# Transformer block: gated attention and pooling, routed experts, final normalisation

A Trainium2 kernel in raw Bass, and a series of changes to it. Each change is traced through the code, then its result is given.

The kernel runs one block over 1024 tokens: RMS normalisation, projections, 16 attention chunks beside windowed pooling, gating, an output product, a router over 16 experts, the expert products and a final normalisation. The sync engine streams weights and tokens, the tensor engine transposes and multiplies into eight PSUM banks, the scalar and vector engines evacuate and do elementwise work, and GPSIMD pools, stages attention operands and gathers and scatters expert rows. The projections split weights and activations into a high and a low part, `w_hi`/`w_lo` and `u_hi`/`u_lo`, and sum three products of them. SBUF is one arena in which tensors of different phases share bytes at fixed offsets. Ordering between engines is explicit, through counting semaphores incremented by the producing instruction and awaited by each consumer, with two-slot buffers indexed by `s`.

## The inputs

The reference program's inputs, by name, type and shape:

~~~text
x: float32 [1, 1024, 1024]
meta_tokens: float32 [16, 1024]
rel_bias: float32 [32, 8]
attn_norm_g: float32 [1, 1024]
w_in: float32 [1, 1024, 3328]
b_in: float32 [1, 3328]
sinks: float32 [1, 8]
pool_w: float32 [1, 4, 128, 128]
pool_scale: float32 [1, 512]
w_attn_out: float32 [1, 512, 1024]
w_pool_out: float32 [1, 512, 1024]
w_o: float32 [1, 1024, 1024]
ffn_norm_g: float32 [1, 1024]
w_router_group: float32 [1, 1024, 4]
b_router_group: float32 [1, 4]
w_router_expert: float32 [1, 1024, 16]
b_router_expert: float32 [1, 4, 4]
w_gate: float32 [1, 16, 1024, 256]
w_up: float32 [1, 16, 1024, 256]
w_down: float32 [1, 16, 256, 1024]
final_norm_g: float32 [1024]
~~~

## The kernel

This version passes the check below. Parts that the changes do not touch are left out, as marked.

~~~python
from contextlib import ExitStack
import numpy as np
import concourse.bass as bass
from concourse import mybir
from concourse.alu_op_type import AluOpType as ALU
ACT = mybir.ActivationFunctionType
AX = mybir.AxisListType
F32 = mybir.dt.float32
F32R = mybir.dt.float32r
I32 = mybir.dt.int32
ds = bass.ds
P = 128
D = 1024
KT = D // P
SEQ = 1024
TT = SEQ // P
HALF = 512
CHUNK = 64
NCH = SEQ // CHUNK
META = 16
PAD = CHUNK - META
STREAM = CHUNK + SEQ
UCOLS = META + SEQ
WIDE = (0, 352, 696, UCOLS)
NHEADS, NKV, HD = 8, 2, 64
NQT = NHEADS // NKV
KEYS = 2 * CHUNK + META
POOL_WINDOWS = (2, 4, 8, 16)
BUCKETS, MAX_DIST = 32, 128
REL0 = 3 * CHUNK + META - 1
RELS = 272
ZP, ZK, ZV, ZQ = 0, 4, 5, 6
NPROJ = 10
NGATE = 2 * KT
NBLK = NPROJ + NGATE + KT
NG, EPG = 4, 4
NE = NG * EPG
DE = 256
SLOT = 128
MAXT = 32
NPK = 2 * TT
NR = NG + NE
LAST_GROUPS = ((0, 1), (1, 3), (3, 5), (5, 7), (7, 8))
EPS = 1e-6
NEG = -1e30
C_ID, C_ROW, C_LT, C_ONE, C_U16 = 0, 128, 256, 384, 512
C_THR = 768
C_J = 802
C_TOK = 835
C_W4 = 843
C_DUMP = 847
NCONST = 848
G_A, G_B, G_PS, G_SINK, G_RB = 0, 8, 34, 38, 42
G_B2 = G_RB + NR
NPARAM = G_B2 + NGATE
def bc(ap, axis, n):
    ap = ap.unsqueeze(axis)
    shape = list(ap.shape)
    shape[axis] = n
    return ap.broadcast_to(shape)
def after(eng, sem, value):
    if isinstance(value, int) and value <= 0:
        return
    eng.wait_ge(sem, value)
def build(nc, A, out):
    ctx = ExitStack()
    with ctx:
        base = 16512
        ctx.enter_context(nc.sbuf_tensor("arena", [P, 53200], F32))
        def at(name, shape, dt, off):
            return nc.alloc_sbuf_tensor_at(name, shape, dt, offset=base + off)
        def sem(name):
            return ctx.enter_context(nc.semaphore(name))
# ... lines 74 to 79 left out
        u_hi = at("u_hi", [P, KT, UCOLS], F32R, U0)
        u_lo = at("u_lo", [P, KT, UCOLS], F32R, U0 + KT * UCOLS * 4)
        raw = at("raw", [P, 2, 1024], F32, W0)
        w_hi = at("w_hi", [P, 2, 1024], F32R, W0 + 8192)
        w_lo = at("w_lo", [P, 2, 1024], F32R, W0 + 16384)
        x_in = at("x_in", [P, TT, D], F32, O0)
        u_tok = at("u_tok", [P, 4, D], F32, Z0)
        meta_in = at("meta_in", [META, D], F32, Z0 + 16384)
        meta_u = at("meta_u", [META, D], F32, Z0 + 20480)
        junk = at("junk", [P, D], F32, Z0 + 24576)
        meta_g = at("meta_g", [P, KT, META], F32, Z0 + 28672)
        z = at("z", [P, NPROJ, STREAM], F32, Z0)
        bias = at("bias", [P, 3, NQT, KEYS], F32, T0)
        prob = at("prob", [P, 2, NQT, KEYS], F32, T0 + 6912)
        q_bd = at("q_bd", [P, 2, NQT, P], F32, T0 + 11520)
        v_sl = at("v_sl", [P, 2, P], F32, T0 + 15616)
        v_tok = at("v_tok", [P, 2, P], F32, T0 + 16640)
# ... lines 97 to 143 left out
        sg = at("sg", [P, 2, DE], F32, 65536)
        ha = at("ha", [P, 2, DE], F32, 67584)
        he = at("he", [P, 2, DE], F32, 69632)
        h_t = at("h_t", [P, 2, 2, P], F32, 71680)
        y_sb = at("y_sb", [P, 2, D], F32, 73728)
        y_g = at("y_g", [P, TT, 2, D], F32, O0)
        o_sb = at("o_sb", [P, 4, D], F32, 0)
        gfin = at("gfin", [P, D], F32, 16384)
        cst = at("cst", [P, NCONST], F32, C0)
        par = at("par", [P, NPARAM], F32, C0 + 18304)
        pool_w = at("pool_w", [P, NQT, P], F32, C0 + 3648)
        sig = at("sig", [P, 2, SEQ], F32, C0 + 5696)
        gffn = at("gffn", [P, D], F32, C0 + 13888)
        st = at("st", [P, 8, TT + 1], F32, C0 + 17984)
        negsink = at("negsink", [P, NQT], F32, C0 + 18272)
        gates = at("gates", [P, MAXT + 1], F32, C0 + 5696)
        idx = at("idx", [P, MAXT + 1], I32, C0 + 5696 + 160)
        dest = at("dest", [P, MAXT + 1], I32, C0 + 5696 + 768)
        texp_i = at("texp_i", [1, MAXT + 2], I32, C0 + 5696 + 384)
        idx_s = at("idx_s", [P, 2], I32, C0 + 5696 + 576)
        dest_s = at("dest_s", [P, 2], I32, C0 + 5696 + 608)
        spare = at("spare", [P, 4], F32, C0 + 5696 + 704)
        gatew = at("gatew", [P, NPK], F32, C0 + 5696 + 640)
        junk2 = at("junk2", [P, D], F32, C0 + 5696 + 1024)
        ident = cst[:, C_ID:C_ID + P]
        bank = [ctx.enter_context(nc.psum_tensor(f"bank{i}{i + 1}", [P, 2, HALF], F32)) for i in range(0, 8, 2)]
        def bk(i):
            return bank[i // 2][:, i % 2, :]
        rel_d = nc.dram_tensor("rel_scratch", (CHUNK, NHEADS, RELS), F32, kind="Internal")
        u2_d = nc.dram_tensor("u2_scratch", (SEQ, D), F32, kind="Internal")
        sig_d = nc.dram_tensor("sig_scratch", (NGATE, P, SEQ), F32, kind="Internal")
        y_d = nc.dram_tensor("y_scratch", (2 * SEQ + P, D), F32, kind="Internal")
        consts_in, rest_in, relw_in = sem("consts_in"), sem("rest_in"), sem("relw_in")
        x_loaded = [sem(f"x_loaded{i}") for i in range(TT)]
        meta_loaded = sem("meta_loaded")
        blk_loaded = [sem(f"blk_loaded{i}") for i in range(2)]
        blk_hi, blk_lo = sem("blk_hi"), sem("blk_lo")
        sumsq, ms_ready, rt_ready, rstd_ready = sem("sumsq"), sem("ms_ready"), sem("rt_ready"), sem("rstd_ready")
        chain = sem("chain")
# ... lines 183 to 209 left out
        gu_done, sg_ready, ha_ready, he_ready = sem("gu_done"), sem("sg_ready"), sem("ha_ready"), sem("he_ready")
        he_turned, ht_ready, down_done = sem("he_turned"), sem("ht_ready"), sem("down_done")
        y_a, y_b = sem("y_a"), sem("y_b")
        y_stored = [sem(f"y_stored{i}") for i in range(2)]
        yg_in = [sem(f"yg_in{i}") for i in range(TT)]
        gfin_in, h_sum, last_ss, out_ready = sem("gfin_in"), sem("h_sum"), sem("last_ss"), sem("out_ready")
        h_half = sem("h_half")
        out_stored = [sem(f"out_stored{i}") for i in range(4)]
        meta_ready = sem("meta_ready")
        meta_scaled = sem("meta_scaled")
        blended = sem("blended")
        negmax = sem("negmax")
        pool_chain = sem("pool_chain")
        gz_half_done, sig_half_ready = sem("gz_half_done"), sem("sig_half_ready")
        sig_stored = [sem(f"sig_stored{i}") for i in range(2)]
        sig_in, wo_in, wo_hi_ready, wo_lo_ready = sem("sig_in"), sem("wo_in"), sem("wo_hi_ready"), sem("wo_lo_ready")
        tiles_known, dest_copied = sem("tiles_known"), sem("dest_copied")
        spare_done = sem("spare_done")
        blk = ctx.enter_context(nc.Block())
        def pairs(eng, n, body):
            body(0, 0)
            body(1, 1)
            with eng.Fori(1, n // 2) as r:
                for s in range(2):
                    body(r * 2 + s, s)
        @blk.sync
        def _(sp):
            sp.dma_start(cst[:], A["consts"]).then_inc(consts_in, 16)
            for i in range(4):
                sp.dma_start(x_in[:, i, :], A["x"][i]).then_inc(x_loaded[i], 16)
            sp.dma_start(par[:], A["params"]).then_inc(consts_in, 16)
            for i in range(4, TT):
                sp.dma_start(x_in[:, i, :], A["x"][i]).then_inc(x_loaded[i], 16)
            sp.dma_start(meta_in[:], A["meta"]).then_inc(meta_loaded, 16)
            def load_block(src, m, s):
                after(sp, blk_hi, m - 1)
                after(sp, blk_lo, m - 1)
                sp.dma_start(raw[:, s, :], src).then_inc(blk_loaded[s], 16)
            load_block(A["w_seq"][0], 0, 0)
            load_block(A["w_seq"][1], 1, 1)
            sp.dma_start(rel_w[:], A["rel_bias"]).then_inc(relw_in, 16)
            sp.dma_start(rel_oh[:], A["rel_onehot"]).then_inc(relw_in, 16)
            sp.dma_start(pool_w[:], A["pool_w"]).then_inc(rest_in, 16)
            sp.dma_start(gffn[:], A["g_ffn"].partition_broadcast(P)).then_inc(rest_in, 16)
            sp.wait_ge(rel_copied, 1)
            sp.dma_start(rel_d.ap().rearrange("q h n -> h q n"), bc(rel_sb[:], 1, CHUNK)).then_inc(rel_stored, 16)
            sp.wait_ge(rel_stored, 16)
            for ver in range(3):
                for g in range(NKV):
                    rows = slice(64 * g, 64 * g + 64)
                    band0 = g * NQT * RELS + REL0 - CHUNK
                    sp.dma_start(bias[rows, ver, :, 0:2 * CHUNK],
                                 bass.AP(rel_d, band0, [[NHEADS * RELS - 1, CHUNK], [RELS, NQT], [1, 2 * CHUNK]])).then_inc(bias_in, 16)
                    meta0 = g * NQT * RELS + REL0 + PAD - CHUNK * (ver + 1)
                    sp.dma_start(bias[rows, ver, :, 2 * CHUNK:KEYS],
                                 bass.AP(rel_d, meta0, [[NHEADS * RELS - 1, CHUNK], [RELS, NQT], [1, META]])).then_inc(bias_in, 16)
            def load_blocks(a, b):
                with sp.Fori(a // 2, b // 2) as r:
                    for s in range(2):
                        load_block(A["w_seq"][ds(r * 2 + s, 1)].rearrange("o p n -> p (o n)"), r * 2 + s, s)
            load_blocks(2, NPROJ + NGATE + 2)
            sp.wait_ge(att_lo, NCH)
            sp.dma_start(wo_raw[:], A["w_o"].rearrange("k p n -> p k n")).then_inc(wo_in, 16)
            sp.dma_start(w_r[:], A["w_router"]).then_inc(rest_in, 16)
            load_blocks(NPROJ + NGATE + 2, NBLK)
            for i in range(TT):
# ... lines 276 to 279 left out
                sp.dma_start(raw[:, m % 2, :], A["x"][i]).then_inc(blk_loaded[m % 2], 16)
            sp.wait_ge(tiles_known, 1)
            more = sp.value_load(texp_i[0:1, MAXT:MAXT + 1], min_val=5, max_val=13) + 2
            def load_expert(j, s):
                e = sp.value_load(texp_i[0:1, ds(j, 1)], min_val=0, max_val=NE - 1)
                after(sp, gu_done, j - 1)
                sp.dma_start(w_gu[:, s, :, :], A["w_gu"][ds(e, 1)].rearrange("o p (k n) -> p (o k) n", k=KT)).then_inc(gu_in[s], 16)
                after(sp, down_done, j - 1)
                sp.dma_start(w_d[:, s, :, :], A["w_d"][ds(e, 1)].rearrange("o p (k n) -> p (o k) n", k=2)).then_inc(d_in[s], 16)
            load_expert(0, 0)
            load_expert(1, 1)
            with sp.Fori(1, more + 1) as r:
                for s in range(2):
                    load_expert(r * 2 + s, s)
            sp.wait_ge(down_done, more * 2 + 2)
            sp.dma_start(gfin[:], A["g_fin"].partition_broadcast(P)).then_inc(gfin_in, 16)
            for s in range(2):
                sp.wait_ge(y_stored[s], more * 16 + 16)
            for i in range(TT):
                sp.dma_start(y_g[:, i, :, :], y_d.ap()[0:2 * SEQ, :].rearrange("(c i p) n -> i p c n", c=2, i=TT)[i]).then_inc(yg_in[i], 16)
            for i in range(TT):
                sp.wait_ge(out_ready, i + 1)
                sp.dma_start(out[i], o_sb[:, i % 4, :]).then_inc(out_stored[i % 4], 16)
            for s in range(4):
                sp.wait_ge(out_stored[s], 16 * TT // 4)
        @blk.tensor
        def _(pe):
            mm = nc.tensor.matmul
            pe.wait_ge(consts_in, 32)
            n = 0
            for hf in range(2):
                for i in range(4):
                    pe.wait_ge(u_scaled, 4 * hf + i + 1)
                for k in range(KT):
                    after(pe, u_hi_ready, n - 1)
                    after(pe, u_lo_ready, n - 1)
                    for i in range(4):
                        last = nc.tensor.transpose(bk(n % 2)[:, i * P:(i + 1) * P], u_tok[:, i, k * P:(k + 1) * P], ident)
                    last.then_inc(u_turned, 1)
                    n += 1
            pe.wait_ge(meta_scaled, 1)
            for k in range(KT):
                last = nc.tensor.transpose(bk(2)[:, k * META:(k + 1) * META], meta_u[:, k * P:(k + 1) * P],
                                           cst[0:META, C_ID:C_ID + META])
            last.then_inc(u_turned, 1)
            pe.wait_ge(relw_in, 32)
            mm(bk(3)[0:NHEADS, 0:RELS], rel_w[:], rel_oh[:], start=True, stop=True).then_inc(rel_mm, 1)
            def product(dst, s, k, wk, cols, first, last_):
                hi, lo = wk
                wh, wl = w_hi[:, s, k * P:(k + 1) * P], w_lo[:, s, k * P:(k + 1) * P]
                mm(dst, wh, hi[:, cols], start=first, stop=False)
                mm(dst, wh, lo[:, cols], start=False, stop=False)
                return mm(dst, wl, hi[:, cols], start=False, stop=last_)
            pe.wait_ge(u_hi_ready, 17)
            pe.wait_ge(u_lo_ready, 17)
            pe.wait_ge(rel_copied, 1)
            def project(n, s):
# ... lines 337 to 363 left out
            def turn_probs(f, s):
                pe.wait_ge(probs, f + 1)
                after(pe, pt_ready, f)
                after(pe, ptm_ready, f)
                for t in range(NQT):
                    nc.tensor.transpose(bk(2)[:, t * P:(t + 1) * P], prob[:, s, t, 0:2 * CHUNK], ident)
                    last = nc.tensor.transpose(bk(3)[0:META, t * P:(t + 1) * P], prob[:, s, t, 2 * CHUNK:KEYS], ident)
                last.then_inc(p_turned, 1)
# ... lines 372 to 387 left out
            def att_step(f, s, next_=True):
                if next_:
                    scores(f + 1, 1 - s)
                gate_half(f, s, 0)
                turn_probs(f, s)
                gate_half(f, s, 1)
                attend(f, s)
# ... lines 395 to 445 left out
            def turn_u2(i):
                pe.wait_ge(u2_ready, i + 1)
                after(pe, u2t_ready, i)
                for k in range(KT):
                    last = nc.tensor.transpose(bk(4 + k // 4)[:, (k % 4) * P:(k % 4 + 1) * P], u2[:, i % 2, k * P:(k + 1) * P], ident)
                last.then_inc(u2_turned, 1)
            def route(i):
                pe.wait_ge(u2t_ready, i + 1)
                for k in range(KT):
                    last = mm(bk(6)[:, i * NR:(i + 1) * NR], u2_t[:, i % 2, k, :], w_r[:, k, :], start=k == 0, stop=k == KT - 1)
                last.then_inc(routed, 1)
# ... lines 457 to 473 left out
            def turn_x(j, s, r):
                pe.wait_ge(xg_in[s], r * 16 + 16)
                after(pe, xt_a, j)
                after(pe, xt_b, j)
                for k in range(KT):
                    last = nc.tensor.transpose(bk(k // 4)[:, (k % 4) * P:(k % 4 + 1) * P], xg[:, s, k * P:(k + 1) * P], ident)
                last.then_inc(x_turned, 1)
# ... lines 481 to 488 left out
            def turn_h(j, s):
                pe.wait_ge(he_ready, j + 1)
                after(pe, ht_ready, j)
                for k in range(2):
                    last = nc.tensor.transpose(bk(4)[:, k * P:(k + 1) * P], he[:, s, k * P:(k + 1) * P], ident)
                last.then_inc(he_turned, 1)
# ... lines 495 to 503 left out
            def expert_pair(r):
                for s in range(2):
                    j = r * 2 + s
                    first = isinstance(r, int) and j == 0
                    gate_up(j, s, r)
                    if not first:
                        turn_h(j - 1, 1 - s)
                    turn_x(j + 1, 1 - s, r + s)
                    if not first:
                        down(j - 1, 1 - s, r - 1 + s)
# ... lines 514 to 521 left out
        def _(act):
            fn = nc.scalar.activation
            def round_block(s, loads):
                act.wait_ge(blk_loaded[s], loads * 16)
                fn(w_hi[:, s, :], raw[:, s, :], ACT.Copy).then_inc(blk_hi, 1)
            for i in range(4):
                act.wait_ge(x_loaded[i], 16)
                after(act, sumsq, i)
                fn(junk[:], x_in[:, i, :], ACT.Square, accum_out=st[:, 0, i:i + 1]).then_inc(sumsq, 1)
            act.wait_ge(ms_ready, 1)
            fn(st[:, 2, 0:4], st[:, 1, 0:4], ACT.Sqrt).then_inc(rt_ready, 1)
            for i in range(4, TT):
                act.wait_ge(x_loaded[i], 16)
                act.wait_ge(sumsq, i)
                fn(junk[:], x_in[:, i, :], ACT.Square, accum_out=st[:, 0, i:i + 1]).then_inc(sumsq, 1)
            act.wait_ge(meta_loaded, 16)
            act.wait_ge(sumsq, TT)
            fn(junk[0:META, :], meta_in[:], ACT.Square, accum_out=st[0:META, 0, TT:TT + 1]).then_inc(sumsq, 1)
            act.wait_ge(ms_ready, 2)
            fn(st[:, 2, 4:TT], st[:, 1, 4:TT], ACT.Sqrt)
            fn(st[0:META, 2, TT:TT + 1], st[0:META, 1, TT:TT + 1], ACT.Sqrt).then_inc(rt_ready, 1)
            round_block(0, 1)
            round_block(1, 1)
            act.wait_ge(consts_in, 32)
            n = 0
            for hf in range(2):
                for k in range(KT):
                    act.wait_ge(u_turned, n + 1)
                    fn(u_hi[:, k, META + hf * HALF:META + (hf + 1) * HALF], bk(n % 2), ACT.Copy, scale=par[:, G_A + k:G_A + k + 1]).then_inc(u_hi_ready, 1)
                    n += 1
            act.wait_ge(meta_ready, 1)
            fn(u_hi[:, :, 0:META], meta_g[:], ACT.Copy).then_inc(u_hi_ready, 1)
            act.wait_ge(rel_mm, 1)
            fn(rel_sb[:], bk(3)[0:NHEADS, 0:RELS], ACT.Copy).then_inc(rel_copied, 1)
            act.wait_ge(zeroed, 1)
            def read_proj(n, s, loads):
# ... lines 558 to 569 left out
            act.wait_ge(vm_turned, 1)
            fn(v_meta[:], bk(5)[0:META, 0:P], ACT.Copy).then_inc(vm_ready, 1)
            def copy_v(f, s):
                act.wait_ge(v_turned, f + 1)
                after(act, attended, f - 1)
                fn(v_tok[:, s, :], bk(5)[:, 0:P], ACT.Copy).then_inc(v_copied, 1)
            def exponents(f, s):
                act.wait_ge(max_ready, f + 1)
                for t in range(NQT):
                    fn(prob[:, s, t, :], prob[:, s, t, :], ACT.Exp, bias=softs[:, s, 1, t:t + 1],
                       accum_out=softs[:, s, 3, t:t + 1])
                fn(softs[:, s, 4, :], softs[:, s, 2, :], ACT.Exp).then_inc(exps, 1)
            def keep_hi(f, s):
                act.wait_ge(attended, f + 1)
                o4 = bk(4).rearrange("p (t q) -> p t q", t=NQT)
                for g in range(NKV):
                    rows = slice(64 * g, 64 * g + 64)
                    last = fn(o_hi[rows, :, ds(f * CHUNK, CHUNK)], o4[rows, :, 64 * g:64 * g + 64], ACT.Copy)
                last.then_inc(att_hi, 1)
            def copy_pt(f, s):
                act.wait_ge(p_turned, f + 1)
                after(act, attended, f - 1)
                fn(p_t[:, s, :], bk(2), ACT.Copy).then_inc(pt_ready, 1)
            def sig_half(f, s, c, r):
                act.wait_ge(gz_half_done, f * 2 + (c + 1))
                if c == 0:
                    after(act, sig_stored[s], r * 16)
                fn(sig[:, s, c * HALF:(c + 1) * HALF], bk(6 + c), ACT.Sigmoid,
                   bias=par[:, ds(f + (G_B2 if c else G_B + NPROJ), 1)]).then_inc(sig_half_ready, 1)
            def att_step(f, s, r, next_=True, prev=True):
                if prev:
                    keep_hi(f - 1, 1 - s)
                if next_:
                    copy_v(f + 1, 1 - s)
                    exponents(f + 1, 1 - s)
                sig_half(f, s, 0, r)
                copy_pt(f, s)
                sig_half(f, s, 1, r)
                act.wait_ge(sig_half_ready, f * 2 + 2)
                act.dma_start(sig_d.ap()[ds(f, 1)].rearrange("o p n -> p (o n)"), sig[:, s, :]).then_inc(sig_stored[s], 16)
                round_block(s, r + (NPROJ // 2 + 2))
            copy_v(0, 0)
# ... lines 612 to 621 left out
            def load_sig(ft):
                act.dma_start(sig[:], sig_d.ap().rearrange("(b t) p n -> t p b n", b=2)[ds(ft, 1)].rearrange(
                    "o p b n -> p (o b) n")).then_inc(sig_in, 16)
            for s in range(2):
                act.wait_ge(sig_stored[s], 16 * NGATE // 2)
            load_sig(0)
            for gi in range(NQT):
# ... lines 629 to 650 left out
            def sumsq_h(i):
                act.wait_ge(h_ready, i + 1)
                act.wait_ge(sumsq, TT + 1 + i)
                fn(junk2[:], h[:, i, :], ACT.Square, accum_out=st[:, 0, i:i + 1]).then_inc(sumsq, 1)
                act.wait_ge(ms_ready, 3 + i)
                fn(st[:, 2, i:i + 1], st[:, 1, i:i + 1], ACT.Sqrt).then_inc(rt_ready, 1)
            def copy_u2t(i):
                act.wait_ge(u2_turned, i + 1)
                after(act, routed, i - 1)
                fn(u2_t[:, i % 2, :, :].rearrange("p (a k) n -> p a (k n)", a=2), bank[2][:, :, :], ACT.Copy).then_inc(u2t_ready, 1)
# ... lines 661 to 673 left out
            def copy_xt(j, s):
                act.wait_ge(x_turned, j + 1)
                after(act, gu_done, j - 1)
                fn(x_t[:, s, 0:4, :].rearrange("p k n -> p (k n)"), bk(0), ACT.Copy).then_inc(xt_a, 1)
            def gate_sig(j, s):
                act.wait_ge(gu_done, j + 1)
                after(act, ha_ready, j - 1)
                fn(sg[:, s, :], bk(2 + s)[:, 0:DE], ACT.Sigmoid).then_inc(sg_ready, 1)
            def copy_ht(j, s):
                act.wait_ge(he_turned, j + 1)
                after(act, down_done, j - 1)
                fn(h_t[:, s, :, :].rearrange("p k n -> p (k n)"), bk(4)[:, 0:2 * P], ACT.Copy).then_inc(ht_ready, 1)
            def keep_y(j, s, r):
                act.wait_ge(down_done, j + 1)
                after(act, y_stored[s], r * 16)
                fn(y_sb[:, s, 0:HALF], bk(6), ACT.Copy).then_inc(y_a, 1)
            def expert_pair(r):
                for s in range(2):
                    j = r * 2 + s
                    first = isinstance(r, int) and j == 0
                    gate_sig(j, s)
                    if not first:
                        copy_ht(j - 1, 1 - s)
                    copy_xt(j + 1, 1 - s)
                    if not first:
                        keep_y(j - 1, 1 - s, r - 1 + s)
            copy_xt(0, 0)
            expert_pair(0)
            expert_pair(1)
            with act.Fori(2, more + 1) as r:
                expert_pair(r)
            copy_ht(more * 2 + 1, 1)
            keep_y(more * 2 + 1, 1, more)
            for n, (a, b) in enumerate(LAST_GROUPS):
                for i in range(a, b):
                    act.wait_ge(h_sum, i + 1)
                    after(act, last_ss, i)
                    fn(junk2[:], h[:, i, :], ACT.Square, accum_out=st[:, 0, i:i + 1]).then_inc(last_ss, 1)
                act.wait_ge(ms_ready, 3 + TT + n)
                fn(st[:, 2, a:b], st[:, 1, a:b], ACT.Sqrt).then_inc(rt_ready, 1)
        @blk.vector
        def _(dve):
            v = nc.vector
            steps = [0]
            def link(ins):
                steps[0] += 1
                ins.then_inc(chain, 1)
                dve.wait_ge(chain, steps[0])
            def mean_sq(c, rows=P):
                return v.tensor_scalar(st[0:rows, 1, c[0]:c[1]], st[0:rows, 0, c[0]:c[1]], 1.0 / D, EPS, ALU.mult, ALU.add)
            def inverse_root(c, rows=P):
                ms, rt, y, a, b = (st[0:rows, j, c[0]:c[1]] for j in range(1, 6))
                link(v.reciprocal(y, rt))
                link(v.tensor_tensor(a, y, y, ALU.mult))
                link(v.tensor_tensor(b, a, ms, ALU.mult))
                link(v.tensor_scalar(a, b, -0.5, 1.5, ALU.mult, ALU.add))
                link(v.tensor_tensor(y, y, a, ALU.mult))
            def keep_lo(m, s):
                dve.wait_ge(blk_hi, m + 1)
                v.tensor_tensor(w_lo[:, s, :], raw[:, s, :], w_hi[:, s, :].bitcast(F32), ALU.subtract).then_inc(blk_lo, 1)
            dve.wait_ge(sumsq, 4)
            mean_sq((0, 4)).then_inc(ms_ready, 1)
            dve.wait_ge(rt_ready, 1)
            inverse_root((0, 4))
            for i in range(4):
                v.tensor_scalar(u_tok[:, i, :], x_in[:, i, :], st[:, 3, i:i + 1], None, ALU.mult).then_inc(u_scaled, 1)
            dve.wait_ge(consts_in, 32)
            n = 0
            def u_lo_step(hf, k, n):
                dve.wait_ge(u_hi_ready, n + 1)
                cols = slice(META + hf * HALF, META + (hf + 1) * HALF)
                v.scalar_tensor_tensor(out=u_lo[:, k, cols], in0=bk(n % 2), scalar=par[:, G_A + k:G_A + k + 1],
                                       in1=u_hi[:, k, cols].bitcast(F32), op0=ALU.mult, op1=ALU.subtract).then_inc(u_lo_ready, 1)
            dve.wait_ge(sumsq, TT + 1)
            mean_sq((4, TT))
            mean_sq((TT, TT + 1), META).then_inc(ms_ready, 1)
            dve.wait_ge(rt_ready, 2)
            inverse_root((4, TT))
            inverse_root((TT, TT + 1), META)
            v.tensor_scalar(meta_u[:], meta_in[:], st[0:META, 3, TT:TT + 1], None, ALU.mult).then_inc(meta_scaled, 1)
            for k in range(KT):
                u_lo_step(0, k, k)
            dve.wait_ge(u_turned, KT)
            for i in range(4, TT):
                v.tensor_scalar(u_tok[:, i - 4, :], x_in[:, i, :], st[:, 3, i:i + 1], None, ALU.mult).then_inc(u_scaled, 1)
            for k in range(KT):
                u_lo_step(1, k, KT + k)
            dve.wait_ge(u_turned, 2 * KT + 1)
            v.tensor_tensor(meta_g[:], bk(2)[:, 0:KT * META].rearrange("p (k n) -> p k n", k=KT),
                            bc(par[:, G_A:G_A + KT], 2, META), ALU.mult).then_inc(meta_ready, 1)
            dve.wait_ge(u_hi_ready, 2 * KT + 1)
            v.tensor_tensor(u_lo[:, :, 0:META], meta_g[:], u_hi[:, :, 0:META].bitcast(F32), ALU.subtract).then_inc(u_lo_ready, 1)
            keep_lo(0, 0)
            keep_lo(1, 1)
            dve.wait_ge(u_lo_ready, 2 * KT + 1)
            v.memset(z[:, ZK:ZV + 1, 0:PAD], 0.0)
            v.memset(q_bd[:], 0.0)
            v.tensor_scalar(negsink[:], par[:, G_SINK:G_SINK + NQT], -1.0, None, ALU.mult).then_inc(zeroed, 1)
            def read_proj(n, s):
                dve.wait_ge(proj_done, n + 1)
                v.tensor_scalar(z[:, ds(n, 1), PAD + WIDE[2]:STREAM].rearrange("p o n -> p (o n)"),
                                bk(3 * s + 2)[:, 0:WIDE[3] - WIDE[2]],
                                par[:, ds(n + G_B, 1)], None, ALU.add).then_inc(proj_read1, 1)
                keep_lo(n + 2, s)
            pairs(dve, NPROJ, read_proj)
            dve.wait_ge(bias_in, 12 * 16)
            v.memset(bias[:, 0, :, 0:PAD], NEG)
            v.memset(bias[:, 0, :, 2 * CHUNK:KEYS], NEG).then_inc(bias_masked, 1)
            dve.wait_ge(bias_masked, 1)
            def add_bias(f, s, ver):
# ... lines 784 to 813 left out
            def copy_ptm(f, s):
                dve.wait_ge(p_turned, f + 1)
                after(dve, attended, f - 1)
                v.tensor_copy(p_tm[:, s, :], bk(3)[0:META, :]).then_inc(ptm_ready, 1)
            def att_step(f, s, ver=2, next_=True, prev=True):
                if prev:
                    keep_out_lo(f - 1, 1 - s)
                if next_:
                    add_bias(f + 1, 1 - s, ver)
                    normalise(f + 1, 1 - s)
                copy_ptm(f, s)
                keep_lo(f + (NPROJ + 2), s)
# ... lines 826 to 850 left out
            def keep_mix_lo(ft, q):
                dve.wait_ge(mix_hi_ready, ft + 1)
                v.tensor_tensor(mix_lo[:, ds(ft, 1), :].rearrange("p o (c n) -> p (o c) n", c=2), bank[2 * q][:, :, :],
                                mix_hi[:, ds(ft, 1), :].bitcast(F32).rearrange("p o (c n) -> p (o c) n", c=2),
                                ALU.subtract).then_inc(mix_lo_ready, 1)
# ... lines 856 to 887 left out
            def first_of_max(x, mx, tmp, oh):
                link(v.tensor_reduce(mx, x, AX.X, ALU.max))
                link(v.tensor_tensor(tmp, x, bc(mx, 2, EPG), ALU.is_equal))
                link(v.tensor_tensor(tmp, tmp, w4, ALU.mult))
                link(v.tensor_reduce(r1[:, 15, :], tmp, AX.X, ALU.max))
                link(v.tensor_tensor(oh, tmp, bc(r1[:, 15, :], 2, EPG), ALU.is_equal))
# ... lines 894 to 938 left out
            link(v.tensor_reduce(texp[:, 0, 0:1], texp[:, 1, 0:MAXT // 2], AX.X, ALU.add))
            v.tensor_scalar(texp_i[0:1, MAXT:MAXT + 1], texp[0:1, 0, 0:1], -3.0, None, ALU.add).then_inc(tiles_known, 1)
            link(v.tensor_tensor(pos[:], bk(0)[:, 0:P].rearrange("p (i e) -> p i e", i=TT), off[:, 0:TT, :], ALU.add))
            link(v.scalar_tensor_tensor(out=pos[:], in0=bc(nt16[:, 1, :], 1, TT), scalar=float(SLOT), in1=pos[:],
# ... lines 943 to 960 left out
                v.tensor_tensor(tokgate[:, c * TT:(c + 1) * TT, 0, :], onj[:, c * TT:(c + 1) * TT, :],
                                bc(cst[:, C_TOK:C_TOK + TT], 2, MAXT + 1), ALU.mult)
            v.tensor_tensor(tokgate[:, :, 1, :], onj[:], bc(gatew[:], 2, MAXT + 1), ALU.mult).then_inc(onehots, 1)
            dve.wait_ge(sorted_, 1)
            v.memset(spare[:], 0.0)
            v.tensor_copy(gates[:], bk(2)[:, MAXT + 1:2 * (MAXT + 1)])
            v.tensor_scalar(dest[:], bk(2)[:, 2 * (MAXT + 1):3 * (MAXT + 1)], cst[:, C_DUMP:C_DUMP + 1], None, ALU.add)
            v.tensor_copy(idx[:], bk(2)[:, 0:MAXT + 1]).then_inc(plan_ready, 1)
            dve.wait_ge(plan_ready, 1)
            more = dve.value_load(texp_i[0:1, MAXT:MAXT + 1], min_val=5, max_val=13) + 2
            def copy_xt(j, s):
                dve.wait_ge(x_turned, j + 1)
                after(dve, gu_done, j - 1)
                v.tensor_copy(x_t[:, s, 4:8, :].rearrange("p k n -> p (k n)"), bk(1)).then_inc(xt_b, 1)
            def hidden(j, s):
                dve.wait_ge(sg_ready, j + 1)
                v.scalar_tensor_tensor(out=ha[:, s, :], in0=bk(2 + s)[:, 0:DE], scalar=gates[:, ds(j, 1)],
                                       in1=sg[:, s, :], op0=ALU.mult, op1=ALU.mult).then_inc(ha_ready, 1)
                dve.wait_ge(ha_ready, j + 1)
                after(dve, he_turned, j - 1)
                v.tensor_tensor(he[:, s, :], ha[:, s, :], bk(2 + s)[:, DE:2 * DE], ALU.mult).then_inc(he_ready, 1)
            def keep_y(j, s, r):
                dve.wait_ge(down_done, j + 1)
                after(dve, y_stored[s], r * 16)
                v.tensor_copy(y_sb[:, s, HALF:D], bk(7)).then_inc(y_b, 1)
            def expert_pair(r):
                for s in range(2):
                    j = r * 2 + s
                    first = isinstance(r, int) and j == 0
                    hidden(j, s)
                    copy_xt(j + 1, 1 - s)
                    if not first:
                        keep_y(j - 1, 1 - s, r - 1 + s)
            copy_xt(0, 0)
            expert_pair(0)
            expert_pair(1)
            with dve.Fori(2, more + 1) as r:
                expert_pair(r)
            keep_y(more * 2 + 1, 1, more)
            dve.wait_ge(gfin_in, 16)
            def add_experts(a, b):
                for i in range(a, b):
                    dve.wait_ge(yg_in[i], 16)
                    v.tensor_tensor(h[:, i, :], h[:, i, :], y_g[:, i, 0, :], ALU.add).then_inc(h_half, 1)
                for i in range(a, b):
                    dve.wait_ge(h_half, i + 1)
                    v.tensor_tensor(h[:, i, :], h[:, i, :], y_g[:, i, 1, :], ALU.add).then_inc(h_sum, 1)
            add_experts(*LAST_GROUPS[0])
            for n, (a, b) in enumerate(LAST_GROUPS):
                dve.wait_ge(last_ss, b)
                mean_sq((a, b)).then_inc(ms_ready, 1)
                if n + 1 < len(LAST_GROUPS):
                    add_experts(*LAST_GROUPS[n + 1])
                dve.wait_ge(rt_ready, 3 + TT + n)
                inverse_root((a, b))
                for i in range(a, b):
                    after(dve, out_stored[i % 4], 16 * (i // 4))
                    v.scalar_tensor_tensor(out=o_sb[:, i % 4, :], in0=h[:, i, :], scalar=st[:, 3, i:i + 1], in1=gfin[:],
                                           op0=ALU.mult, op1=ALU.mult).then_inc(out_ready, 1)
        @blk.gpsimd
        def _(pool):
            g = nc.gpsimd
            psteps = [0]
            def link(ins):
                psteps[0] += 1
                ins.then_inc(pool_chain, 1)
                pool.wait_ge(pool_chain, psteps[0])
            pool.wait_ge(proj_read0, NQT)
            pool.wait_ge(proj_read1, NQT)
            for gi, win in enumerate(POOL_WINDOWS):
                p = z[:, ZP + gi, PAD:STREAM]
# ... lines 1032 to 1039 left out
            g.memset(pool_a[:, 0:1], 0.0).then_inc(pooled, 1)
            pool.wait_ge(pooled, 1)
            pool.wait_ge(proj_read0, NPROJ)
            pool.wait_ge(proj_read1, NPROJ)
            pool.wait_ge(zeroed, 1)
            def stage(f, s):
                after(pool, scored, f - 1)
                after(pool, v_ready, f)
                for gg in range(NKV):
                    rows = slice(64 * gg, 64 * gg + 64)
                    g.tensor_copy(q_bd[rows, s, :, 64 * gg:64 * gg + 64],
                                  z[rows, ZQ:ZQ + NQT, ds(f * CHUNK + CHUNK, CHUNK)]).then_inc(q_ready, 1)
                pool.wait_ge(q_ready, f * 2 + 2)
                after(pool, v_turned, f - 1)
                g.tensor_copy(v_sl[:, s, :], z[:, ZV, ds(f * CHUNK, 2 * CHUNK)]).then_inc(v_ready, 1)
            pairs(pool, NCH, stage)
            pool.wait_ge(plan_ready, 1)
            for s in range(2):
                pool.wait_ge(u2_stored[s], 16 * TT // 2)
            more = pool.value_load(texp_i[0:1, MAXT:MAXT + 1], min_val=5, max_val=13) + 2
            def carry_waits():
                g.tensor_tensor(spare[:, 2:3], spare[:, 0:1], spare[:, 1:2], ALU.add).then_inc(spare_done, 1)
            def gather(j, s, r, carried):
                after(pool, xg_in[s], r * 16)
                after(pool, spare_done, carried)
                g.tensor_copy(idx_s[:, s:s + 1], idx[:, ds(j, 1)]).then_inc(idx_copied, 1)
                pool.wait_ge(idx_copied, j + 1)
                after(pool, x_turned, j - 1)
                carry_waits()
                g.indirect_dma_start(xg[:, s, :], None, u2_d.ap(),
                                     bass.IndirectOffsetOnAxis(ap=idx_s[:, s:s + 1], axis=0)).then_inc(xg_in[s], 16)
            def scatter(j, s, r, carried):
                after(pool, y_stored[s], r * 16)
                pool.wait_ge(spare_done, carried)
                g.tensor_copy(dest_s[:, s:s + 1], dest[:, ds(j, 1)]).then_inc(dest_copied, 1)
                pool.wait_ge(dest_copied, j + 1)
                pool.wait_ge(y_a, j + 1)
                pool.wait_ge(y_b, j + 1)
                after(pool, y_stored[1 - s], (r + s) * 16)
                carry_waits()
                g.indirect_dma_start(y_d.ap(), bass.IndirectOffsetOnAxis(ap=dest_s[:, s:s + 1], axis=0),
                                     y_sb[:, s, :], None).then_inc(y_stored[s], 16)
            gather(0, 0, 0, 0)
            gather(1, 1, 0, 1)
            gather(2, 0, 1, 2)
            gather(3, 1, 1, 3)
            scatter(0, 0, 0, 4)
            with pool.Fori(1, more) as r:
                for s in range(2):
                    gather(r * 2 + (s + 2), s, r + 1, r * 4 + (2 * s + 1))
                    scatter(r * 2 + (s - 1), 1 - s, r - 1 + s, r * 4 + (2 * s + 2))
            gather(more * 2 + 2, 0, more + 1, more * 4 + 1)
            scatter(more * 2 - 1, 1, more - 1, more * 4 + 2)
            scatter(more * 2, 0, more, more * 4 + 3)
            scatter(more * 2 + 1, 1, more, more * 4 + 4)
def constants():
    c = np.zeros((P, NCONST), np.float32)
    p = np.arange(P)
    c[:, C_ID:C_ID + P] = np.eye(P)
    c[:, C_ROW:C_ROW + P] = p[None]
    c[:, C_LT:C_LT + P] = p[:, None] < p[None]
    c[:, C_ONE:C_ONE + P] = 1
    e = np.arange(NE)
    c[:, C_U16:C_U16 + NE * NE] = (e[None] < e[:, None]).reshape(1, -1)
    c[:, C_THR:C_THR + MAXT + 2] = SLOT * np.arange(MAXT + 2)
    c[:, C_J:C_J + MAXT + 1] = np.arange(MAXT + 1)
    c[:, C_TOK:C_TOK + TT] = p[:, None] + P * np.arange(TT)[None]
    c[:, C_W4:C_W4 + EPG] = [4, 3, 2, 1]
    c[:, C_DUMP] = 2 * SEQ + p
    return c
def rel_onehot():
    rel = np.arange(RELS) - REL0
    n = np.abs(rel)
    half, exact = BUCKETS // 2, BUCKETS // 4
    steps = half - exact
    far = exact + sum((n * n >= exact * exact * 2 ** k).astype(int) for k in range(1, steps + 1))
    bucket = np.where(rel > 0, half, 0) + np.where(n < exact, n, np.minimum(far, half - 1))
    return (np.arange(BUCKETS)[:, None] == bucket[None]).astype(np.float32)
def layout(inp):
# ... lines 1119 to 1122 left out
    def blocks(w):
        k, n = w.shape[0] // P, w.shape[1] // P
        return w.reshape(k, P, n, P).transpose(2, 1, 0, 3).reshape(n, P, k * P)
    wb = blocks(w_in[:, cols])
    br = blocks(np.concatenate([f["w_attn_out"][0][heads], f["w_pool_out"][0]], axis=0))
    def col(v):
        return v.reshape(-1, P).T
    sink = np.repeat(f["sinks"][0].reshape(NKV, 1, NQT), CHUNK, axis=1).reshape(P, NQT)
    rb = np.broadcast_to(np.concatenate([f["b_router_group"][0], f["b_router_expert"][0].reshape(-1)]), (P, NR))
    kp = lambda w: w.reshape(w.shape[0], -1, P, w.shape[-1]).transpose(0, 2, 1, 3)
    return {
        "consts": constants(),
        "rel_onehot": rel_onehot(),
        "x": f["x"].reshape(TT, P, D),
        "meta": f["meta_tokens"],
        "params": np.concatenate([col(f["attn_norm_g"][0]), col(b_in[cols]), col(f["pool_scale"][0]), sink, rb,
                                  col(b_in[cols])[:, NPROJ:]], axis=1),
        "w_seq": np.concatenate([wb, br], axis=0),
        "w_o": f["w_o"][0].reshape(KT, P, D),
        "rel_bias": f["rel_bias"],
        "pool_w": f["pool_w"][0].transpose(1, 0, 2),
        "g_ffn": f["ffn_norm_g"][0],
        "g_fin": f["final_norm_g"],
# ... lines 1146 to 1149 left out
def kernel(**inputs):
# ... lines 1151 to 1154 left out
    aps = {k: nc.dram_tensor(k, a.shape, mybir.dt.from_np(a.dtype), kind="ExternalInput").ap() for k, a in arrays.items()}
    out = nc.dram_tensor("out", (TT, P, D), F32, kind="ExternalOutput").ap()
# ... lines 1157 to 1160 left out
~~~

## The check

Each version is built for the chip and then run in the instruction-level simulator with its race detector on. The run must end, and the outputs must be finite and agree with the reference within bounds. A version can fail by a data race (a PSUM bank conflict among them), a semaphore race, a deadlock, NaN or inf, wrong values, a read of memory that it has not written, or a refusal by the build. The simulator fills memory that was never written with NaN and refuses most reads of bytes that still belong to an earlier tile.

## Change 1, to the kernel above

~~~diff
--- before.py
+++ after.py
@@ -41,6 +41,7 @@
 NPK = 2 * TT
 NR = NG + NE
 LAST_GROUPS = ((0, 1), (1, 3), (3, 5), (5, 7), (7, 8))
+WARM = 24
 EPS = 1e-6
 NEG = -1e30
 C_ID, C_ROW, C_LT, C_ONE, C_U16 = 0, 128, 256, 384, 512
@@ -83,11 +84,11 @@
         w_hi = at("w_hi", [P, 2, 1024], F32R, W0 + 8192)
         w_lo = at("w_lo", [P, 2, 1024], F32R, W0 + 16384)
         x_in = at("x_in", [P, TT, D], F32, O0)
-        u_tok = at("u_tok", [P, 4, D], F32, Z0)
-        meta_in = at("meta_in", [META, D], F32, Z0 + 16384)
-        meta_u = at("meta_u", [META, D], F32, Z0 + 20480)
-        junk = at("junk", [P, D], F32, Z0 + 24576)
-        meta_g = at("meta_g", [P, KT, META], F32, Z0 + 28672)
+        u_tok = at("u_tok", [P, TT, D], F32, Z0)
+        meta_in = at("meta_in", [META, D], F32, Z0 + 32768)
+        meta_u = at("meta_u", [META, D], F32, Z0 + 36864)
+        meta_g = at("meta_g", [P, KT, META], F32, Z0 + 40960)
+        junk = at("junk", [P, D], F32, T0)
         z = at("z", [P, NPROJ, STREAM], F32, Z0)
         bias = at("bias", [P, 3, NQT, KEYS], F32, T0)
         prob = at("prob", [P, 2, NQT, KEYS], F32, T0 + 6912)
@@ -305,16 +306,19 @@
         @blk.tensor
         def _(pe):
             mm = nc.tensor.matmul
-            pe.wait_ge(consts_in, 32)
+            pe.wait_ge(consts_in, 16)
+            for _ in range(WARM):
+                nc.tensor.transpose(bk(3)[:, 0:P], ident, ident)
             n = 0
             for hf in range(2):
                 for i in range(4):
                     pe.wait_ge(u_scaled, 4 * hf + i + 1)
                 for k in range(KT):
-                    after(pe, u_hi_ready, n - 1)
-                    after(pe, u_lo_ready, n - 1)
+                    after(pe, u_hi_ready, n - 3)
+                    after(pe, u_lo_ready, n - 3)
                     for i in range(4):
-                        last = nc.tensor.transpose(bk(n % 2)[:, i * P:(i + 1) * P], u_tok[:, i, k * P:(k + 1) * P], ident)
+                        last = nc.tensor.transpose(bk(4 + n % 4)[:, i * P:(i + 1) * P],
+                                                   u_tok[:, 4 * hf + i, k * P:(k + 1) * P], ident)
                     last.then_inc(u_turned, 1)
                     n += 1
             pe.wait_ge(meta_scaled, 1)
@@ -547,7 +551,7 @@
             for hf in range(2):
                 for k in range(KT):
                     act.wait_ge(u_turned, n + 1)
-                    fn(u_hi[:, k, META + hf * HALF:META + (hf + 1) * HALF], bk(n % 2), ACT.Copy, scale=par[:, G_A + k:G_A + k + 1]).then_inc(u_hi_ready, 1)
+                    fn(u_hi[:, k, META + hf * HALF:META + (hf + 1) * HALF], bk(4 + n % 4), ACT.Copy, scale=par[:, G_A + k:G_A + k + 1]).then_inc(u_hi_ready, 1)
                     n += 1
             act.wait_ge(meta_ready, 1)
             fn(u_hi[:, :, 0:META], meta_g[:], ACT.Copy).then_inc(u_hi_ready, 1)
@@ -742,7 +746,7 @@
             def u_lo_step(hf, k, n):
                 dve.wait_ge(u_hi_ready, n + 1)
                 cols = slice(META + hf * HALF, META + (hf + 1) * HALF)
-                v.scalar_tensor_tensor(out=u_lo[:, k, cols], in0=bk(n % 2), scalar=par[:, G_A + k:G_A + k + 1],
+                v.scalar_tensor_tensor(out=u_lo[:, k, cols], in0=bk(4 + n % 4), scalar=par[:, G_A + k:G_A + k + 1],
                                        in1=u_hi[:, k, cols].bitcast(F32), op0=ALU.mult, op1=ALU.subtract).then_inc(u_lo_ready, 1)
             dve.wait_ge(sumsq, TT + 1)
             mean_sq((4, TT))
@@ -751,11 +755,12 @@
             inverse_root((4, TT))
             inverse_root((TT, TT + 1), META)
             v.tensor_scalar(meta_u[:], meta_in[:], st[0:META, 3, TT:TT + 1], None, ALU.mult).then_inc(meta_scaled, 1)
-            for k in range(KT):
+            for k in range(KT // 2):
                 u_lo_step(0, k, k)
-            dve.wait_ge(u_turned, KT)
             for i in range(4, TT):
-                v.tensor_scalar(u_tok[:, i - 4, :], x_in[:, i, :], st[:, 3, i:i + 1], None, ALU.mult).then_inc(u_scaled, 1)
+                v.tensor_scalar(u_tok[:, i, :], x_in[:, i, :], st[:, 3, i:i + 1], None, ALU.mult).then_inc(u_scaled, 1)
+            for k in range(KT // 2, KT):
+                u_lo_step(0, k, k)
             for k in range(KT):
                 u_lo_step(1, k, KT + k)
             dve.wait_ge(u_turned, 2 * KT + 1)
~~~

The change adds warm-up transposes, gives `u_tok` all `TT` tiles, rotates the transposes through banks 4 to 7 and moves `junk` to `T0`. Two things are to be checked: whether every tensor sharing bytes with `junk` at `T0` is written only after the last `ACT.Square` into `junk`, and whether `consts_in` at 16 proves that `cst` has landed before `ident` is read.

`junk` takes 4096 bytes at `T0`. `bias` spans 3 × 4 × 144 × 4 = 6912 bytes from `T0`, and `prob` starts at `T0 + 6912`, so of the printed tensors at `T0` only `bias` meets it. The last square, into `junk[0:META, :]`, brings `sumsq` to 9. The vector engine awaits that 9 before its second `ms_ready`, the scalar engine awaits `ms_ready, 2` before it raises `rel_copied`, and the sync engine awaits `rel_copied` before any `bias` load. This place holds.

The sync engine issues the loads of `cst` and `par`, each with `.then_inc(consts_in, 16)` and no wait between them. Both cover 128 partitions, so 16 DMA engines each post +1 per load as their own share lands. Eight engines done with both loads give 16 while the other eight still owe their part of `cst`. The Trainium skill's page "DMA: Bandwidth & Descriptors" states this of two DMAs in flight on one semaphore. `pe.wait_ge(consts_in, 16)` can therefore pass early, and the first warm-up transpose reads `ident` unordered: a semaphore race.

Verdict: it fails with a semaphore race.

Result: the version failed with a semaphore race.

~~~text
SemaphoreRace: PE (I-414) waits for semaphore $100 consts_in >= 16, which can be met by SP (I-137) (incremented it to 16) and also by SP (I-142) (incremented it to 32): on hardware the wait may pass after either.
~~~

## Change 2, to the kernel above

~~~diff
--- before.py
+++ after.py
@@ -40,7 +40,6 @@
 MAXT = 32
 NPK = 2 * TT
 NR = NG + NE
-LAST_GROUPS = ((0, 1), (1, 3), (3, 5), (5, 7), (7, 8))
 EPS = 1e-6
 NEG = -1e30
 C_ID, C_ROW, C_LT, C_ONE, C_U16 = 0, 128, 256, 384, 512
@@ -147,8 +146,8 @@
         h_t = at("h_t", [P, 2, 2, P], F32, 71680)
         y_sb = at("y_sb", [P, 2, D], F32, 73728)
         y_g = at("y_g", [P, TT, 2, D], F32, O0)
-        o_sb = at("o_sb", [P, 4, D], F32, 0)
-        gfin = at("gfin", [P, D], F32, 16384)
+        o_sb = at("o_sb", [P, 2, D], F32, 0)
+        gfin = at("gfin", [P, D], F32, 8192)
         cst = at("cst", [P, NCONST], F32, C0)
         par = at("par", [P, NPARAM], F32, C0 + 18304)
         pool_w = at("pool_w", [P, NQT, P], F32, C0 + 3648)
@@ -213,8 +212,7 @@
         y_stored = [sem(f"y_stored{i}") for i in range(2)]
         yg_in = [sem(f"yg_in{i}") for i in range(TT)]
         gfin_in, h_sum, last_ss, out_ready = sem("gfin_in"), sem("h_sum"), sem("last_ss"), sem("out_ready")
-        h_half = sem("h_half")
-        out_stored = [sem(f"out_stored{i}") for i in range(4)]
+        out_stored = [sem(f"out_stored{i}") for i in range(2)]
         meta_ready = sem("meta_ready")
         meta_scaled = sem("meta_scaled")
         blended = sem("blended")
@@ -299,9 +297,9 @@
                 sp.dma_start(y_g[:, i, :, :], y_d.ap()[0:2 * SEQ, :].rearrange("(c i p) n -> i p c n", c=2, i=TT)[i]).then_inc(yg_in[i], 16)
             for i in range(TT):
                 sp.wait_ge(out_ready, i + 1)
-                sp.dma_start(out[i], o_sb[:, i % 4, :]).then_inc(out_stored[i % 4], 16)
-            for s in range(4):
-                sp.wait_ge(out_stored[s], 16 * TT // 4)
+                sp.dma_start(out[i], o_sb[:, i % 2, :]).then_inc(out_stored[i % 2], 16)
+            for s in range(2):
+                sp.wait_ge(out_stored[s], 16 * TT // 2)
         @blk.tensor
         def _(pe):
             mm = nc.tensor.matmul
@@ -704,13 +702,12 @@
                 expert_pair(r)
             copy_ht(more * 2 + 1, 1)
             keep_y(more * 2 + 1, 1, more)
-            for n, (a, b) in enumerate(LAST_GROUPS):
-                for i in range(a, b):
-                    act.wait_ge(h_sum, i + 1)
-                    after(act, last_ss, i)
-                    fn(junk2[:], h[:, i, :], ACT.Square, accum_out=st[:, 0, i:i + 1]).then_inc(last_ss, 1)
-                act.wait_ge(ms_ready, 3 + TT + n)
-                fn(st[:, 2, a:b], st[:, 1, a:b], ACT.Sqrt).then_inc(rt_ready, 1)
+            for i in range(TT):
+                act.wait_ge(h_sum, i + 1)
+                after(act, last_ss, i)
+                fn(junk2[:], h[:, i, :], ACT.Square, accum_out=st[:, 0, i:i + 1]).then_inc(last_ss, 1)
+                act.wait_ge(ms_ready, 3 + TT + i)
+                fn(st[:, 2, i:i + 1], st[:, 1, i:i + 1], ACT.Sqrt).then_inc(rt_ready, 1)
         @blk.vector
         def _(dve):
             v = nc.vector
@@ -998,25 +995,17 @@
                 expert_pair(r)
             keep_y(more * 2 + 1, 1, more)
             dve.wait_ge(gfin_in, 16)
-            def add_experts(a, b):
-                for i in range(a, b):
-                    dve.wait_ge(yg_in[i], 16)
-                    v.tensor_tensor(h[:, i, :], h[:, i, :], y_g[:, i, 0, :], ALU.add).then_inc(h_half, 1)
-                for i in range(a, b):
-                    dve.wait_ge(h_half, i + 1)
-                    v.tensor_tensor(h[:, i, :], h[:, i, :], y_g[:, i, 1, :], ALU.add).then_inc(h_sum, 1)
-            add_experts(*LAST_GROUPS[0])
-            for n, (a, b) in enumerate(LAST_GROUPS):
-                dve.wait_ge(last_ss, b)
-                mean_sq((a, b)).then_inc(ms_ready, 1)
-                if n + 1 < len(LAST_GROUPS):
-                    add_experts(*LAST_GROUPS[n + 1])
-                dve.wait_ge(rt_ready, 3 + TT + n)
-                inverse_root((a, b))
-                for i in range(a, b):
-                    after(dve, out_stored[i % 4], 16 * (i // 4))
-                    v.scalar_tensor_tensor(out=o_sb[:, i % 4, :], in0=h[:, i, :], scalar=st[:, 3, i:i + 1], in1=gfin[:],
-                                           op0=ALU.mult, op1=ALU.mult).then_inc(out_ready, 1)
+            for i in range(TT):
+                dve.wait_ge(yg_in[i], 16)
+                link(v.tensor_tensor(h[:, i, :], h[:, i, :], y_g[:, i, 0, :], ALU.add))
+                v.tensor_tensor(h[:, i, :], h[:, i, :], y_g[:, i, 1, :], ALU.add).then_inc(h_sum, 1)
+                dve.wait_ge(last_ss, i + 1)
+                mean_sq((i, i + 1)).then_inc(ms_ready, 1)
+                dve.wait_ge(rt_ready, 3 + TT + i)
+                inverse_root((i, i + 1))
+                after(dve, out_stored[i % 2], 16 * (i // 2))
+                v.scalar_tensor_tensor(out=o_sb[:, i % 2, :], in0=h[:, i, :], scalar=st[:, 3, i:i + 1], in1=gfin[:],
+                                       op0=ALU.mult, op1=ALU.mult).then_inc(out_ready, 1)
         @blk.gpsimd
         def _(pool):
             g = nc.gpsimd
~~~

The change replaces the grouped final normalisation with a per-tile loop, using two `o_sb` slots, a nearer `gfin` and `link` instead of `h_half`. Two things are to be checked: whether `ms_ready`, `rt_ready` and `last_ss` reach each awaited count for tile `i` in turn, and whether `out_stored[i % 2]` at `16 * (i // 2)` proves the earlier store from that `o_sb` slot done.

`rt_ready` receives 2 increments at the start and 8 from `sumsq_h`, so it stands at 10; `sumsq_h(i)` awaits `ms_ready, 3 + i`, which uses the counts up to 10. For tile `i` the vector engine links the first add, raises `h_sum` to `i + 1` with the second, and awaits `last_ss, i + 1`. The scalar engine's square, released by that `h_sum`, supplies it. `mean_sq((i, i + 1))` then makes `ms_ready` 11 + i, exactly `3 + TT + i`; the `Sqrt` makes `rt_ready` 11 + i, which the vector engine awaits before `inverse_root`. Each wait needs only an earlier step of the same or an earlier tile, so no circle forms.

Slot `i % 2` has held `i // 2` earlier tiles, each store adding 16 to `out_stored[i % 2]`. Tile `i - 2` was itself written only after tile `i - 4`'s store had finished, so one store per semaphore is in flight and 16 × (i // 2) proves the slot free. The closing waits count 4 × 16 = 64. `o_sb` ends at 8192, where `gfin` begins; the load of `gfin` still follows `sp.wait_ge(down_done, more * 2 + 2)`, the count of all expert tiles, so no fetched expert weight is still in use under it.

Verdict: it passes the check.

Result: the version passed the check.

## Change 3, on top of change 2

~~~diff
--- before.py
+++ after.py
@@ -146,8 +146,8 @@
         h_t = at("h_t", [P, 2, 2, P], F32, 71680)
         y_sb = at("y_sb", [P, 2, D], F32, 73728)
         y_g = at("y_g", [P, TT, 2, D], F32, O0)
-        o_sb = at("o_sb", [P, 2, D], F32, 0)
-        gfin = at("gfin", [P, D], F32, 8192)
+        o_sb = at("o_sb", [P, 4, D], F32, 0)
+        gfin = at("gfin", [P, D], F32, 16384)
         cst = at("cst", [P, NCONST], F32, C0)
         par = at("par", [P, NPARAM], F32, C0 + 18304)
         pool_w = at("pool_w", [P, NQT, P], F32, C0 + 3648)
@@ -212,7 +212,8 @@
         y_stored = [sem(f"y_stored{i}") for i in range(2)]
         yg_in = [sem(f"yg_in{i}") for i in range(TT)]
         gfin_in, h_sum, last_ss, out_ready = sem("gfin_in"), sem("h_sum"), sem("last_ss"), sem("out_ready")
-        out_stored = [sem(f"out_stored{i}") for i in range(2)]
+        h_half = sem("h_half")
+        out_stored = [sem(f"out_stored{i}") for i in range(4)]
         meta_ready = sem("meta_ready")
         meta_scaled = sem("meta_scaled")
         blended = sem("blended")
@@ -297,9 +298,9 @@
                 sp.dma_start(y_g[:, i, :, :], y_d.ap()[0:2 * SEQ, :].rearrange("(c i p) n -> i p c n", c=2, i=TT)[i]).then_inc(yg_in[i], 16)
             for i in range(TT):
                 sp.wait_ge(out_ready, i + 1)
-                sp.dma_start(out[i], o_sb[:, i % 2, :]).then_inc(out_stored[i % 2], 16)
-            for s in range(2):
-                sp.wait_ge(out_stored[s], 16 * TT // 2)
+                sp.dma_start(out[i], o_sb[:, i % 4, :]).then_inc(out_stored[i % 4], 16)
+            for s in range(4):
+                sp.wait_ge(out_stored[s], 16 * TT // 4)
         @blk.tensor
         def _(pe):
             mm = nc.tensor.matmul
~~~

The change gives `o_sb` and `out_stored` four slots, moves `gfin`, declares `h_half`, and makes the sync engine's stores index by `i % 4`. Two things are to be checked: whether the `o_sb` slot stored for each tile is the one the vector engine wrote for it, and whether each `out_stored` value the vector engine awaits is reached by stores issued before that wait.

The vector engine's final loop is untouched: it writes `o_sb[:, i % 2, :]`, so only slots 0 and 1 ever receive data. The sync engine now stores `o_sb[:, i % 4, :]`. Tiles 0 and 1 agree. For tile 2 the vector engine awaits `out_stored[0]` at 16, which tile 0's store supplies, writes slot 0 and raises `out_ready` to 3. The sync engine passes `sp.wait_ge(out_ready, i + 1)` and reads slot 2, bytes 8192 to 12288. `gfin` has moved to 16384, and no printed line writes slot 2 through `o_sb`, so the store reads arena bytes that are not its own. The read is refused; on a chip `out[2]` would receive stale bytes.

The waits hold a second fault. Tile 4 awaits `out_stored[0]` at 16 × (4 // 2) = 32, but entry 0 is raised only by the stores of tiles 0 and 4. Tile 4's store needs `out_ready` at 5, which follows that very wait, so the count stays at 16. Tile 2's store needs only `out_ready` at 3, raised two tiles sooner, so the bad read is met first.

Verdict: it reads memory that it has not written, or goes out of bounds.

Result: the version read memory that it had not written, or went out of bounds.

~~~text
RuntimeError: Attempt to read data for sbuf tensor o_sb_116 (id: 74) accessed memory that's potentially conflicting with
  - w_gu_106 (line 70, 
~~~
